# A change to a kernel

A Trainium2 kernel in raw Bass. Each change is traced through the code before it is run; then its result is given, and at the end why.

## The inputs

From the reference program:

~~~python
D_MODEL = 1024
BATCH = 1
SEQ = 256
DEPTH = 2
N_A_LAYERS = DEPTH // 2
N_B_LAYERS = DEPTH - N_A_LAYERS
N_DENSE = (DEPTH + 1) // 2
N_MOE = DEPTH // 2
SSM_WIDTH = D_MODEL
SSM_GROUP = 16
SSM_GROUPS = SSM_WIDTH // SSM_GROUP
SSM_STATE = 64
SSM_CHUNK = 128
DT_MIN = 1e-3
DT_MAX = 1e-1
N_HEADS = 8
QK_NOPE_DIM = 128
QK_ROPE_DIM = 64
V_HEAD_DIM = 128
QK_HEAD_DIM = QK_NOPE_DIM + QK_ROPE_DIM
Q_LORA_RANK = 384
KV_LORA_RANK = 256
ROPE_THETA = 10000.0
Q_BLOCK = 128
SOFTMAX_SCALE = QK_HEAD_DIM ** -0.5
D_FF = 2816
N_EXPERTS = 8
TOP_K = 2
EXPERT_FF = 3584
MOE_BLOCK = 128
NORM_EPS = 1e-6
kernel_name = 'hybrid_s5_mla_moe_yoco'
~~~

The reference program's inputs, by name, type and shape:

~~~text
x: float32 [1, 256, 1024]
c: float32 [1, 1024]
positions: int32 [1, 256]
ada_w: float32 [2, 1024, 6144]
ada_b: float32 [2, 6144]
norm_mix_pre: float32 [2, 1024]
norm_mix_post: float32 [2, 1024]
norm_ffn_pre: float32 [2, 1024]
norm_ffn_post: float32 [2, 1024]
ssm_w_in: float32 [1, 1024, 1024]
ssm_log_step: float32 [1, 64]
ssm_a_re: float32 [1, 64, 64]
ssm_a_im: float32 [1, 64, 64]
ssm_b_re: float32 [1, 64, 64, 16]
ssm_b_im: float32 [1, 64, 64, 16]
ssm_c_re: float32 [1, 64, 16, 64]
ssm_c_im: float32 [1, 64, 16, 64]
ssm_d: float32 [1, 1024]
ssm_w_out: float32 [1, 1024, 2048]
kv_ada_w: float32 [1024, 2048]
kv_ada_b: float32 [2048]
kv_norm: float32 [1024]
mla_w_dkv: float32 [1024, 320]
mla_kv_norm: float32 [256]
mla_w_ukv: float32 [256, 2048]
mla_w_dq: float32 [1, 1024, 384]
mla_q_norm: float32 [1, 384]
mla_w_uq: float32 [1, 384, 1536]
mla_w_o: float32 [1, 1024, 1024]
ffn_w_gu: float32 [1, 1024, 5632]
ffn_w_down: float32 [1, 2816, 1024]
moe_router: float32 [1, 1024, 8]
moe_w_gu: float32 [1, 8, 1024, 7168]
moe_w_down: float32 [1, 8, 3584, 1024]
~~~

## The kernel

This version passes the check below. Parts that the changes do not touch are left out, as marked.

~~~python
import concourse.bass as bass
from concourse import mybir
from contextlib import ExitStack
import numpy as np
FP32 = mybir.dt.float32
FP32R = mybir.dt.float32r
I32 = mybir.dt.int32
U32 = mybir.dt.uint32
ALU = mybir.AluOpType
ACT = mybir.ActivationFunctionType
AX = mybir.AxisListType
P = 128
D = 1024
T = 256
TB = T // P
KD = D // P
BANK = 512
WCOLS = 4096
# ... lines 19 to 25 left out
HEADS, NOPE, ROPE, VD = 8, 128, 64, 128
QLORA, KVLORA = 384, 256
SCALE = float((NOPE + ROPE) ** -0.5)
HALF = ROPE // 2
# ... lines 30 to 32 left out
FG = 256
# ... lines 34 to 44 left out
C_ID, C_MASK, C_TRI, C_ONES, C_IOTA, C_FREQ = 0, 128, 256, 384, 512, 640
# ... lines 46 to 48 left out
V_KVNORM, V_KVLORA, V_QNORM, V_SSMD, V_ADAB, V_C = 64, 72, 74, 77, 85, 197
V_STEP, V_ARE, V_AIM = 205, 237, 269
V_N = 301
A_SHM, A_SCM, A_GM, A_SHF, A_SCF, A_GF, A_KV = 0, 8, 16, 24, 32, 40, 96
# ... lines 53 to 80 left out
def tile_list():
    tiles = [("ada", i, WCOLS) for i in range(4)]
    tiles += [("w_in", i, WCOLS) for i in range(2)]
    tiles += [("ada", i, WCOLS) for i in range(4, ADA_TILES)]
    tiles += [("w_out", i, WCOLS) for i in range(4)]
    tiles += [("ffn_" + kind, g, WCOLS // (1 + (kind == "dn" and 2 * g + 2 > F_GROUPS)))
              for kind, g in tile_order(F_GROUPS)]
# ... lines 88 to 95 stand in the diff
    ctx = ExitStack()
    sems = {}
    def S(name):
        if name not in sems:
            sems[name] = ctx.enter_context(nc.semaphore(name))
        return sems[name]
    at_byte = {}
    def sb(name, cols, dt=FP32, rows=P):
        at_byte[name] = -(-nc.sbuf_base // 32) * 32
        return ctx.enter_context(nc.sbuf_tensor(name, [rows, cols], dt))
    TILES = tile_list()
    N0 = len(TILES)
    AT = {(w, i): n for n, (w, i, _) in enumerate(TILES)}
    SUMMED = [AT["ada", t] for t in DVE_ADA]
    def tile_done(n):
        if n in SUMMED:
            return S("ada_summed"), SUMMED.index(n) + 1
        return S("tile_used"), n + 1 - sum(m < n for m in SUMMED)
    with ctx:
        ring = sb("ring", SLOTS * WCOLS)
        cons = sb("cons", C_N)
        vec = sb("vec", V_N)
        x = sb("x", TB * D)
        xn = sb("xn", TB * D)
        hT = sb("hT", KD * T)
        hsT = sb("hsT", KD * T)
# ... lines 122 to 131 left out
        rope = sb("rope", 2 * TB * HALF)
# ... lines 133 to 140 left out
        s_hi, s_lo = rounded("s_hi", "xn", 0, KD * T), rounded("s_lo", "hsT", 0, KD * T)
        psum = ctx.enter_context(nc.psum_tensor("psum", [P, 8 * BANK], FP32))
        ident = cons[:, C_ID:C_ID + P]
        ones = cons[:, C_ONES:C_ONES + P]
        iota = cons[:, C_IOTA:C_IOTA + P]
        def bank(b, o=0, n=BANK, p0=0, p1=P):
            return psum[p0:p1, b * BANK + o:b * BANK + o + n]
# ... lines 148 to 157 left out
        def cols(ap, o, n=1):
            return ap[:, o:o + n]
        m = Area()
        b_re, b_im, c_re, c_im = (m.take(1024) for _ in range(4))
# ... lines 162 to 167 left out
        tabs = [(m.take(512), m.take(512)) for _ in range(2)]
        turns, mag, cf_re, cf_im = (m.take(PAIRS) for _ in range(4))
# ... lines 170 to 174 left out
        rot = [cols(xn, 0, 1024), cols(xn, 1024, 1024), cols(hsT, 0, 1024)]
        cn_re = cols(hsT, 1024, 1024)
        bb = [cols(hsT, 0, 1024), cols(hsT, 1024, 1024)]
# ... lines 178 to 185 left out
        ckv = m.take(TB * (KVLORA + 2 * ROPE))
        cq = m.take(TB * QLORA)
        ckvT = m.take(2 * T)
        krT = m.take(T)
        cqT = m.take(3 * T)
        kT = m.take(HEADS * T)
        vv = m.take(TB * HEADS * VD)
        qT = m.take(HEADS * T)
        qr = m.take(TB * HEADS * ROPE)
# ... lines 195 to 199 left out
        oT = hsT
# ... lines 201 to 208 left out
        ye_hi, ye_lo = rounded("ye_hi", "hsT", 0, D), rounded("ye_lo", "hsT", D, D)
        xeT = cols(hsT, 0, D)
        acc = hT
# ... lines 212 to 214 left out
        oh1, oh2, msel, gsel, posn = (m.take(TB * 8) for _ in range(5))
        gg = m.take(3 * TB)
        cnt, over, incl, rank, ones8 = (m.take(8) for _ in range(5))
# ... lines 218 to 225 left out
        def tile_wait(eng, n):
            eng.wait_ge(S(f"tile_loaded{n % SLOTS}"), 16 * (n // SLOTS + 1))
        def tile(n, o=0, w=WCOLS):
            return ring[:, (n % SLOTS) * WCOLS + o:(n % SLOTS) * WCOLS + o + w]
        NORMS = {"mix0": 0, "mix0p": 4, "ffn0": 8, "ffn0p": 12, "mix1": 16, "kvl": 20, "ql": 24,
                 "mix1p": 28, "ffn1": 32, "ffn1p": 36}
# ... lines 232 to 238 stand in the diff
        def _(sp):
            sp.dma_start(vec[:, :], a["vec"]).then_inc(S("vec_loaded"), 16)
            sp.dma_start(cons[:, :], a["cons"]).then_inc(S("cons_loaded"), 16)
            sp.dma_start(x[:, :].rearrange("p (b d) -> p b d", b=TB),
                         a["x"].rearrange("(b p) d -> p b d", p=P)).then_inc(S("x_loaded"), 16)
            for n, (w, i, c) in enumerate(TILES):
# ... lines 245 to 247 left out
                if n == AT["w_in", 1]:
# ... lines 249 to 251 left out
            def expert_tiles(j, e):
                for t in range(E_TILES):
                    kind, g = tile_order(E_GROUPS)[t]
                    n = N0 + t
                    sp.wait_ge(S("tile_used"), tile_done(n - SLOTS)[1] + E_TILES * j)
                    src = a["e_gu"][e, g, :, :] if kind == "gu" else a["e_dn"][e, g, :, :]
                    sp.dma_start(tile(n), src).then_inc(S(f"tile_loaded{n % SLOTS}"), 16)
# ... lines 259 to 262 left out
            with sp.Fori(EXPERTS, ITEMS) as j:
# ... lines 264 to 266 left out
                with sp.Else():
                    sp.nop()
# ... lines 269 to 273 left out
        def _(act):
# ... lines 275 to 278 left out
            def squares(tag, src, junk, wait, n, src1=None):
                k = NORMS[tag]
                act.activation(cols(tab_junk, k // 4), cols(ones, 0), ACT.Sqrt)
                act.wait_ge(S(wait) if isinstance(wait, str) else wait, n)
                act.activation(junk, src, ACT.Square, accum_out=cols(stat, k)).then_inc(S("squares"), 1)
                if src1 is not None:
                    act.activation(cols(hsT, D, D), src1, ACT.Square, accum_out=cols(stat, k + 1)
                                   ).then_inc(S("squares"), 1)
                root(tag)
            def normed(tag):
                k = NORMS[tag] + 2
                act.wait_ge(S("rstd"), k // 4 + 1)
                act.activation(cols(xn, D, D), cols(x, D, D), ACT.Copy, scale=cols(stat, k + 1)
                               ).then_inc(S("normed_act"), 1)
            def modulate(turned, scale, shift, dst):
                for k in ACT_SLICES:
                    act.wait_ge(S("turned"), 4 * TURNED.index(turned) + k // 2 + 1)
                    act.activation(cols(dst, k * T, T), bank(k // 2, (k % 2) * T, T), ACT.Identity,
                                   scale=cols(mcol, scale + k), bias=cols(adaC, shift + k)
                                   ).then_inc(S("mod_act"), 1)
            def ada_row(i, t):
                act.wait_ge(*tile_done(AT["ada", t]))
                if i >= 1:
                    act.wait_ge(S("ada_turned"), i)
                act.activation(rowbuf[0:1, :], bank(6 + i % 2, 0, BANK, 0, 1), ACT.Copy).then_inc(S("ada_row"), 1)
            act.wait_ge(S("vec_loaded"), 16)
            act.activation(cact[:, :], cols(vec, V_C, KD), ACT.Silu).then_inc(S("cact"), 1)
            act.wait_ge(S("cons_loaded"), 16)
            squares("mix0", cols(x, 0, D), cols(xn, 0, D), "x_loaded", 16)
            normed("mix0")
            act.wait_ge(S("theta"), 1)
            act.activation(q[4], q[3], ACT.Sin).then_inc(S("theta_sin"), 1)
            act.activation(q[5], q[3], ACT.Sin, scale=0.5).then_inc(S("theta_sin"), 1)
# ... lines 312 to 314 left out
            modulate("mix0", 0, A_SHM, hT)
            act.wait_ge(S("rope_turns"), 1)
            act.activation(cols(rope, 64, 64), rp[0], ACT.Sin, scale=TWO_PI).then_inc(S("rope_tab"), 1)
            act.activation(cols(rope, 0, 64), rp[1], ACT.Sin, scale=TWO_PI).then_inc(S("rope_tab"), 1)
            def tables(k):
# ... lines 320 to 326 left out
                act.activation(sin, ph_a, ACT.Sin, scale=TWO_PI).then_inc(S("table"), 1)
                act.activation(ph_b, ph_a, ACT.Abs).then_inc(S("phase_abs"), 1)
                act.wait_ge(S("phase_abs"), k + 1)
                act.activation(cos, ph_b, ACT.Sin, scale=-TWO_PI, bias=half_pi).then_inc(S("table"), 1)
            tables(0)
            act.wait_ge(S("blocks_loaded"), 16)
            act.activation(c_im, c_im, ACT.Copy, scale=-1.0).then_inc(S("c_negated"), 1)
            act.wait_ge(*tile_done(AT["w_in", 1]))
            for k in ACT_SLICES:
                act.activation(cols(hT, k * T, T), bank(k // 2, (k % 2) * T, T), ACT.Copy).then_inc(S("u_act"), 1)
            act.wait_ge(S("bb_turned"), 4)
            act.activation(bbT[1], psum[:, 6 * BANK:8 * BANK], ACT.Copy).then_inc(S("bbT_im"), 1)
            act.activation(cn_re, c_re, ACT.Copy, scale=-1.0).then_inc(S("c_negated"), 1)
# ... lines 340 to 346 left out
            for k in range(KD):
                act.wait_ge(S("y_skip"), k + 1)
                act.activation(cols(hT, k * T, T), cols(hT, k * T, T), ACT.Gelu_apprx_tanh
# ... lines 350 to 352 left out
                for k_ in range(KD - 1) if k == KD - 2 else [k] if k == KD - 1 else []:
                    act.wait_ge(S("y_gelu"), k_ + 1)
                    act.activation(s_hi[:, k_ * T:(k_ + 1) * T], cols(hT, k_ * T, T), ACT.Copy
                                   ).then_inc(S("s_hi"), 1)
            def split(q0, n, o, quarters, j=0, first=0):
                for i in range(first, quarters):
# ... lines 359 to 363 left out
                    act.activation(w_hi[qn % 4][:, :], tile(n, i * QUARTER, QUARTER), ACT.Copy
                                   ).then_inc(S("w_hi"), 1)
            split(Q_OUT, AT["w_out", 0], 0, 4)
            for i in range(4):
                if i < 3:
                    split(Q_OUT + 4 * (i + 1), AT["w_out", i + 1], 0, 4)
# ... lines 370 to 383 left out
            split(Q_FFN, AT["ffn_gu", 0], 0, 4)
            squares("ffn0", cols(x, 0, D), cols(hsT, 0, D), "residual_pool", 1)
            normed("ffn0")
            act.wait_ge(S("gates"), 2)
            act.activation(cols(zz, 0, D), psum[:, 4 * BANK:6 * BANK], ACT.Copy).then_inc(S("gate_row"), 1)
            modulate("ffn0", 8, A_SHF, hT)
            for k in range(KD):
# ... lines 391 to 395 left out
                act.activation(s_hi[:, k * T:(k + 1) * T], cols(hT, k * T, T), ACT.Copy).then_inc(S("s_hi"), 1)
            def swiglu(tag, blocks_, groups, h_hi, sg, n0, q0, j):
# ... lines 398 to 407 left out
                def silu(g):
                    act.wait_ge(S("quarter_used"), used("gu", g))
                    for b in range(blocks_):
                        if blocks_ == 2:
                            if g >= 1:
                                act.wait_ge(S(tag + "_h"), 2 * g - 1 + b)
                            src, dst = bank(2 * (g % 2) + b, 0, FG), cols(sg, b * FG, FG)
                        else:
                            if g >= 2:
                                act.wait_ge(S(tag + "_h"), g - 1 + j * groups)
                            src, dst = bank(g % 2, 0, FG), cols(sg, (g % 2) * FG, FG)
                        act.activation(dst, src, ACT.Silu).then_inc(S(tag + "_silu"), 1)
                def turned(g):
# ... lines 421 to 423 left out
                    act.activation(h_hi[:, (g % 2) * 2 * wide:(g % 2 + 1) * 2 * wide],
                                   bank(TURN_BANK[blocks_][g % 2], 0, 2 * wide),
                                   ACT.Copy).then_inc(S(tag + "_hi"), 1)
# ... lines 427 to 446 left out
                    if g + 2 == groups and blocks_ == 1:
                        item_tokens(j + 1)
            swiglu("f", TB, F_GROUPS, f_hi, f_sg, AT["ffn_gu", 0], Q_FFN, 0)
            squares("ffn0p", psum[:, 4 * BANK:6 * BANK], cols(hsT, 0, D), "quarter_used", Q_EXP,
# ... lines 451 to 475 stand in the diff
                for h in range(n):
                    sc = cols(sc_, (s % 2) * BANK + h * nk, nk)
                    i = STEP_AT[s] + h
# ... lines 479 to 484 stand in the diff
                act.wait_ge(S("p_turned"), s + 1)
                if s >= 2:
                    act.wait_ge(S("o"), s - 1)
                act.activation(cols(probT, (s % 2) * BANK, BANK), bank(2 + s % 2), ACT.Copy).then_inc(S("pT"), 1)
            squares("mix1p", psum[:, 4 * BANK:6 * BANK], cols(hsT, 0, D), *tile_done(AT["wo", 1]),
                    psum[:, 6 * BANK:8 * BANK])
            squares("ffn1", cols(x, 0, D), cols(xn, 0, D), "residual_pool", 3)
            normed("ffn1")
            modulate("ffn1", 32, 48 + A_SHF, hT)
            act.wait_ge(S("top_gap"), 1)
            act.activation(cols(gg, 0, TB), cols(gg, 0, TB), ACT.Exp).then_inc(S("gap_exp"), 1)
            def item_tokens(j):
                act.wait_ge(S("dispatched"), 2 * j + 1)
                for k in range(KD // 2):
                    act.activation(cols(xeT, k * P, P), psum[:, 6 * BANK + k * P:6 * BANK + (k + 1) * P],
                                   ACT.Identity, scale=cols(mcol, 32 + k), bias=cols(adaC, 48 + A_SHF + k)
                                   ).then_inc(S("xe_act"), 1)
                act.wait_ge(S("xe_act"), 4 * j + 4)
                act.activation(xe_hi[:, 0:BANK], cols(xeT, 0, BANK), ACT.Copy).then_inc(S("xe_hi"), 1)
                act.wait_ge(S("xe_dve"), 4 * j + 4)
                act.activation(xe_hi[:, BANK:D], cols(xeT, BANK, BANK), ACT.Copy).then_inc(S("xe_hi"), 1)
            def gated_result(j):
# ... lines 507 to 509 left out
                act.activation(ye_hi[:, 0:BANK], bank(4), ACT.Copy, scale=gate_s).then_inc(S("ye_hi"), 1)
# ... lines 511 to 513 left out
            with act.Fori(0, ITEMS) as j:
# ... lines 515 to 517 left out
                with act.Else():
                    act.nop()
            gated_result(n_items)
            squares("ffn1p", cols(acc, 0, D), cols(hsT, 0, D), "experts_done", 1)
        @block.gpsimd
        def _(pool):
# ... lines 524 to 547 left out
                for dst, tab, g in products[2:] if k == KD - 1 else products:
                    pool.tensor_tensor(four(dst), wide(tab, shape), four(g), ALU.mult
                                       ).then_inc(S("rotated"), 1)
            for i in range(3):
                pool.wait_ge(S("scaled"), i + 1)
# ... lines 553 to 558 stand in the diff
                for c in range(2):
                    pool.wait_ge(S("xe_hi"), 2 * j + c + 1)
                    pool.tensor_tensor(xe_lo[:, c * BANK:(c + 1) * BANK], cols(xeT, c * BANK, BANK),
                                       xe_hi[:, c * BANK:(c + 1) * BANK], ALU.subtract).then_inc(S("xe_lo"), 1)
            item_tokens(0)
            with pool.Fori(0, ITEMS) as j:
                with pool.If(j < n_items):
                    item_tokens(j + 1)
                with pool.Else():
                    pool.nop()
        @block.vector
        def _(dve):
            chained = [0]
            def link(ins):
                chained[0] += 1
                ins.then_inc(S("dve_chain"), 1)
                dve.wait_ge(S("dve_chain"), chained[0])
            def mean_root(tag, width, src=None, junk=None, meanwhile=lambda: None):
                k = NORMS[tag]
                if src is not None:
                    link(dve.scalar_tensor_tensor(junk, src, 1.0, src, ALU.mult, ALU.mult,
                                                  accum_out=cols(stat, k + 1)))
                if tag in SQUARED:
                    dve.wait_ge(S("squares"), SQUARED[tag])
                dve.tensor_scalar(cols(stat, k + 2, 2), cols(stat, k, 2), 1.0 / width, EPS, ALU.mult, ALU.add
# ... lines 584 to 588 left out
            def normed(tag):
                mean_root(tag, D, cols(x, D, D), cols(xn, D, D))
                dve.tensor_scalar(cols(xn, 0, D), cols(x, 0, D), cols(stat, NORMS[tag] + 2), None, ALU.mult
                                  ).then_inc(S("normed"), 1)
            def latent_normed(tag, src, width, step):
                mean_root(tag, width, cols(src, step, width), cols(xn, 512, width))
                for b in range(TB):
                    dve.tensor_scalar(cols(src, b * step, width), cols(src, b * step, width),
                                      cols(stat, NORMS[tag] + 2 + b), None, ALU.mult).then_inc(S("normed"), 1)
            def modulate(turned, scale, shift, dst):
                for k in DVE_SLICES:
                    dve.wait_ge(S("turned"), 4 * TURNED.index(turned) + k // 2 + 1)
                    dve.tensor_scalar(cols(dst, k * T, T), bank(k // 2, (k % 2) * T, T), cols(mcol, scale + k),
                                      cols(adaC, shift + k), ALU.mult, ALU.add).then_inc(S("mod_dve"), 1)
            def ada_cols(t, n, rows, sums_):
                dve.wait_ge(S("ada_turned"), rows)
                dve.wait_ge(S("sum_turned"), sums_)
                link(dve.tensor_tensor(cols(adaC, 4 * t, 4 * (n - t)), bank(5, t * 4, 4 * (n - t)),
                                       cols(vec, V_ADAB + 4 * t, 4 * (n - t)), ALU.add))
            def gains(dst, scale, gain):
                return dve.scalar_tensor_tensor(cols(mcol, dst, KD), cols(adaC, scale, KD), 1.0, cols(vec, gain, KD),
                                                ALU.add, ALU.mult)
            def residual(tag, src, gate, dst):
                k = NORMS[tag] + 2
                for b in range(TB):
                    ins = dve.scalar_tensor_tensor(cols(dst, b * D, D), src[b], cols(stat, k + b), gate,
# ... lines 615 to 620 left out
            def whole_turns(dst, src, scale):
                link(dve.tensor_scalar(dst, src, scale, MAGIC, ALU.mult, ALU.add))
# ... lines 623 to 627 left out
            def cos_phase(dst, turn):
                link(dve.tensor_scalar(dst, turn, 0.25, None, ALU.is_gt))
                return dve.scalar_tensor_tensor(dst, turn, 0.25, dst, ALU.add, ALU.subtract)
            def exact_exp(src, t1, t2, power, rq):
                whole_turns(t1, src, 1.4426950408889634)
                link(dve.scalar_tensor_tensor(t2, t1, -LN2_1, src, ALU.mult, ALU.add))
# ... lines 634 to 646 left out
            step, are, aim = (cols(vec, V_STEP + i * PAIRS, PAIRS) for i in range(3))
# ... lines 648 to 656 left out
            normed("mix0")
# ... lines 658 to 676 left out
            def ada_sum(i, t, dst):
                n = AT["ada", t]
                tile_wait(dve, n)
# ... lines 680 to 713 left out
            dve.wait_ge(*tile_done(AT["w_in", 1]))
            for k in DVE_SLICES:
                dve.tensor_copy(cols(hT, k * T, T), bank(k // 2, (k % 2) * T, T)).then_inc(S("u_dve"), 1)
            dve.wait_ge(S("bb_turned"), 2)
            dve.tensor_copy(bbT[0], psum[:, 4 * BANK:6 * BANK]).then_inc(S("bbT_re"), 1)
# ... lines 719 to 778 left out
            def split(q0, n, quarters, j=0, first=0, last=True):
# ... lines 780 to 785 left out
                if last:
                    dve.wait_ge(S("w_lo"), q0 + quarters + j * E_QUARTERS)
                    dve.nop().then_inc(S("tile_used"), 1)
            for k in range(KD):
# ... lines 790 to 792 left out
                dve.tensor_tensor(s_lo[:, k * T:(k + 1) * T], cols(hT, k * T, T), s_hi[:, k * T:(k + 1) * T],
                                  ALU.subtract).then_inc(S("s_lo"), 1)
            split(Q_OUT, AT["w_out", 0], 4)
            ada_cols(4, ADA_TILES, ADA_TILES - len(DVE_ADA), len(DVE_ADA))
            for dst, scale, gain in ((8, A_SCF, V_FFNPRE), (16, 48 + A_SCM, V_MIXPRE + 8), (24, A_KV + 8, V_KVNORM),
                                     (32, 48 + A_SCF, V_FFNPRE + 8)):
                gains(dst, scale, gain).then_inc(S("mcols"), 1)
            for i, (g, gain) in enumerate(((A_GM, V_MIXPOST), (A_GF, V_FFNPOST), (48 + A_GM, V_MIXPOST + 8),
                                           (48 + A_GF, V_FFNPOST + 8))):
                dve.tensor_tensor(cols(gcol, i * KD, KD), cols(adaC, g, KD), cols(vec, gain, KD), ALU.mult
                                  ).then_inc(S("mcols"), 1)
            dve.wait_ge(S("mcols"), 8)
            for i in range(4):
                if i < 3:
                    split(Q_OUT + 4 * (i + 1), AT["w_out", i + 1], 4)
# ... lines 808 to 819 left out
            dve.wait_ge(S("gates"), 1)
            residual("mix0p", [cols(zz, b * D, D) for b in range(TB)], psum[:, 6 * BANK:8 * BANK], zz)
            normed("ffn0")
            split(Q_FFN, AT["ffn_gu", 0], 2, last=False)
            modulate("ffn0", 8, A_SHF, hT)
            for k in range(KD):
                dve.wait_ge(S("s_hi"), KD + k + 1)
                dve.tensor_tensor(s_lo[:, k * T:(k + 1) * T], cols(hT, k * T, T), s_hi[:, k * T:(k + 1) * T],
                                  ALU.subtract).then_inc(S("s_lo"), 1)
            split(Q_FFN, AT["ffn_gu", 0], 4, first=2)
# ... lines 830 to 877 left out
                    if g + 2 == groups and blocks_ == 1:
                        item_tokens(j + 1)
            swiglu("f", TB, F_GROUPS, f_h, f_hi, f_lo, f_sg, AT["ffn_gu", 0], Q_FFN, 0)
            y_ = [psum[:, (4 + 2 * b) * BANK:(6 + 2 * b) * BANK] for b in range(TB)]
# ... lines 882 to 889 stand in the diff
                c_, s_ = cols(rope, b * HALF, HALF), cols(rope, 64 + b * HALF, HALF)
                if lead:
                    c_, s_ = (v_.unsqueeze(1).broadcast_to([P, lead, HALF]) for v_ in (c_, s_))
                for dst, u1, u2, f1, f2, op in ((dst1, x1, x2, c_, s_, ALU.subtract), (dst2, x1, x2, s_, c_, ALU.add)):
                    link(dve.tensor_tensor(t1, u1, f1, ALU.mult))
                    link(dve.tensor_tensor(t2, u2, f2, ALU.mult))
                    link(dve.tensor_tensor(dst, t1, t2, op))
            for b in range(TB):
                dve.wait_ge(S("ckr"), b + 1)
                o = b * W3
                link(dve.tensor_copy(cols(ckv, o, KVLORA), bank(b, 0, KVLORA)))
                k1, k2 = o + KVLORA, o + KVLORA + HALF
                turn(cols(ckv, k1, HALF), cols(ckv, k2, HALF), bank(b, KVLORA, HALF), bank(b, KVLORA + HALF, HALF),
                     b, 0, cols(ratmp, 0, HALF), cols(ratmp, HALF, HALF))
                dve.tensor_copy(cols(ckv, o + R, ROPE), cols(ckv, k1, ROPE)).then_inc(S("ckv"), 1)
# ... lines 905 to 914 stand in the diff
            heads = lambda ap, o: ap.rearrange("p (h d) -> p h d", h=HEADS)[:, :, o:o + HALF]
            rt = [cols(xn, i * 256, 256).rearrange("p (h d) -> p h d", h=HEADS) for i in range(2)]
            for b in range(TB):
                dve.wait_ge(S("qr_"), b + 1)
                dst = cols(qr, b * 512, 512)
                turn(heads(dst, 0), heads(dst, HALF), heads(bank(4 + b), 0), heads(bank(4 + b), HALF), b, HEADS,
                     rt[0], rt[1])
                dve.nop().then_inc(S("qr"), 1)
# ... lines 923 to 963 left out
            dve.wait_ge(S("gate_row"), 2)
            residual("mix1p", y_, cols(xn, D, D), hsT)
            normed("ffn1")
            modulate("ffn1", 32, 48 + A_SHF, hT)
            def item_tokens(j):
                dve.wait_ge(S("dispatched"), 2 * j + 2)
                for k in range(KD // 2, KD):
                    dve.tensor_scalar(cols(xeT, k * P, P), psum[:, 6 * BANK + k * P:6 * BANK + (k + 1) * P],
                                      cols(mcol, 32 + k), cols(adaC, 48 + A_SHF + k), ALU.mult, ALU.add
                                      ).then_inc(S("xe_dve"), 1)
            def item_places(j):
                for b in range(TB):
                    col = b * (ITEMS + 1) + j
                    col = slice(col, col + 1) if isinstance(j, int) else bass.ds(col, 1)
                    dve.tensor_scalar(cols(pm, b * P, P), iota, posj[:, col], None, ALU.is_equal
# ... lines 979 to 985 stand in the diff
            iota8 = cols(iota, 0, 8)
            iota8b = iota8.unsqueeze(1).broadcast_to([P, TB, 8])
            for b in range(TB):
                link(dve.max(cols(mx, b * 8, 8), cols(lg, b * 8, 8)))
# ... lines 990 to 1033 left out
            for b in range(TB):
                for dst, src in ((posj, posn), (gj, gsel)):
                    link(dve.tensor_tensor(by_rank(tmp24), by_rank(sel), over_rank(cols(src, b * 8, 8)), ALU.mult))
# ... lines 1037 to 1054 left out
            def add_result(j):
                for i in range(4):
                    dve.wait_ge(S("combined"), 4 * j + i + 1)
                    dve.tensor_tensor(cols(acc, i * BANK, BANK), cols(acc, i * BANK, BANK), bank(COMB[i]),
                                      ALU.add).then_inc(S("added"), 1)
# ... lines 1060 to 1065 stand in the diff
                    dve.memset(tmp8, 0.0)
                with dve.Else():
                    dve.nop()
            gated_result(n_items)
            add_result(n_items)
            dve.nop().then_inc(S("experts_done"), 1)
            mean_root("ffn1p", D, cols(acc, D, D), cols(hsT, D, D))
            dve.wait_ge(S("gates"), 4)
            for b in range(TB):
                k = NORMS["ffn1p"] + 2
                link(dve.scalar_tensor_tensor(cols(acc, b * D, D), cols(acc, b * D, D), cols(stat, k + b),
                                              psum[:, 0:2 * BANK], ALU.mult, ALU.mult))
                dve.tensor_tensor(cols(x, b * D, D), cols(x, b * D, D), cols(acc, b * D, D), ALU.add
                                  ).then_inc(S("result"), 1)
        @block.tensor
        def _(pe):
            def turned(tag, src):
                for k in range(KD):
                    for b in range(TB):
                        if k == 0:
                            pe.wait_ge(*((S("normed"), NORMED[tag]) if b == 0 else
                                         (S("normed_act"), TURNED.index(tag) + 1)))
                        mm = pe.transpose(bank(k // 2, (k % 2) * T + b * P, P), cols(src, b * D + k * P, P), ident)
                    if k % 2:
                        mm.then_inc(S("turned"), 1)
            def ada(i, t):
                n = AT["ada", t]
                if i >= 2:
                    pe.wait_ge(S("ada_row"), i - 1)
                tile_wait(pe, n)
# ... lines 1096 to 1098 left out
                mm.then_inc(S("tile_used"), 1)
# ... lines 1100 to 1107 left out
            def sum_turn(i, src):
                pe.wait_ge(S("ada_summed"), i + 1)
                for c in range(4):
                    mm = pe.matmul(bank(5, DVE_ADA[i] * 4 + c, 1), cols(src, c * P, P), cols(ones, 0),
                                   start=True, stop=True)
                mm.then_inc(S("sum_turned"), 1)
            def modulated(tag):
                pe.wait_ge(S("mod_act"), 4 * MODULATED.index(tag) + 4)
                pe.wait_ge(S("mod_dve"), 4 * MODULATED.index(tag) + 4)
            def gates(i, b0):
                for k in range(KD):
                    mm = pe.matmul(bank(b0 + k // 4, (k % 4) * P, P), cols(gcol, i * KD + k).broadcast_to([P, P]),
                                   ident, start=True, stop=True)
                mm.then_inc(S("gates"), 1)
# ... lines 1122 to 1125 left out
            def up_product(q0, banks, hi, lo, width, j, parts=None):
                for i in range(4):
# ... lines 1128 to 1130 left out
                    for b, bk in enumerate(banks):
                        for c in range(2):
                            k = 2 * i + c
                            x0 = k * width + b * P
# ... lines 1135 to 1138 left out
            turned("mix0", xn)
# ... lines 1140 to 1144 left out
            modulated("mix0")
            n = AT["w_in", 0]
            tile_wait(pe, n)
            tile_wait(pe, n + 1)
            for c in range(KD):
                for k in range(KD):
                    mm = pe.matmul(bank(c // 2, (c % 2) * T, T), tile(n + k // 4, (k % 4) * D + c * P, P),
                                   cols(hT, k * T, T), start=(k == 0), stop=(k == KD - 1))
                    if c == KD - 1 and k in (3, 7):
                        mm.then_inc(S("tile_used"), 1)
            pe.wait_ge(S("mcol0"), 1)
            for i in range(2):
                pe.wait_ge(S("bb"), i + 1)
                for k in range(KD):
                    mm = pe.transpose(bank(4 + 2 * i + k // 4, (k % 4) * P, P), cols(bb[i], k * P, P), ident)
                    if k % 4 == 3:
                        mm.then_inc(S("bb_turned"), 1)
            def v(k):
                if k >= 1:
                    pe.wait_ge(S("v_read"), 4 * k)
                for i in range(2):
                    for j in range(PAIRS_KT):
                        r = slice(32 * j, 32 * j + 32)
                        mm = pe.matmul(bank(j, i * T, T),
                                       bbT[i][r, k * P:(k + 1) * P], hT[r, k * T:(k + 1) * T],
# ... lines 1170 to 1205 left out
            for i in range(4):
                if i == 1:
                    pe.wait_ge(S("mcols"), 8)
                    gates(0, 6)
# ... lines 1210 to 1213 left out
            gates(1, 4)
            turned("ffn0", xn)
            def swiglu(tag, blocks_, groups, x_hi, x_lo, width, h_, h_hi, h_lo, q0, j):
                wide_ = blocks_ * P
                def up(g):
# ... lines 1219 to 1222 left out
                    up_product(q0 + quarters_before(groups, "gu", g),
                               (2 * (g % 2), 2 * (g % 2) + 1) if blocks_ == 2 else (g % 2,), x_hi, x_lo, width, j,
                               KD if blocks_ == 2 and g == 0 else None)
                def turn(g):
                    pe.wait_ge(S(tag + "_h"), blocks_ * (g + 1 + j * groups))
                    if g >= 2:
                        pe.wait_ge(S(tag + "_lo"), g - 1 + j * groups)
                    if blocks_ == 1 and g == 0:
                        pe.wait_ge(S("gate_s"), j + 2)
                    for i in range(2):
                        for b in range(blocks_):
                            mm = pe.transpose(bank(TURN_BANK[blocks_][g % 2], i * wide_ + b * P, P),
                                              cols(h_, ((g % 2) * blocks_ + b) * FG + i * P, P), ident)
                    mm.then_inc(S(tag + "_turned"), 1)
                def down(g):
                    pe.wait_ge(S(tag + "_lo"), g + 1 + j * groups)
                    if blocks_ == 2 and g == 0:
                        pe.wait_ge(S("gate_row"), 1)
# ... lines 1241 to 1254 left out
                turn(0)
                if blocks_ == 1:
                    pe.wait_ge(S("added"), 4 * (j + 1))
                for g in range(groups):
                    if g + 2 < groups:
                        up(g + 2)
                    elif g + 2 == groups and blocks_ == 1:
                        dispatch(j + 1)
                    if g + 1 < groups:
                        turn(g + 1)
# ... lines 1265 to 1285 stand in the diff
                for k in range(2):
# ... lines 1287 to 1320 stand in the diff
                    for k in range(kk):
# ... lines 1322 to 1344 stand in the diff
                    pe.wait_ge(S("score_max"), s - 1)
                for h in range(h0, h0 + 2 * n, 2):
                    dst = bank(s % 2, (h - h0) // 2 * nk, nk)
                    pe.matmul(dst, cols(qT, h * T + blk * P, P), cols(kT, h * T, nk), start=True, stop=False)
                    r = slice(64 * (h % 2), 64 * (h % 2) + 64)
                    mm = pe.matmul(dst, qrT[r, blk * 512 + (h // 2) * P:blk * 512 + (h // 2 + 1) * P],
                                   krT[r, 0:nk], start=False, stop=True)
                mm.then_inc(S("score"), 1)
            def turn_probs(s):
                blk, h0, n, nk = STEPS[s]
                pe.wait_ge(S("probs"), s + 1)
                if s >= 2:
                    pe.wait_ge(S("pT"), s - 1)
                for c in range(BANK // P):
                    mm = pe.transpose(bank(2 + s % 2, c * P, P), cols(sc_, (s % 2) * BANK + c * P, P), ident)
                mm.then_inc(S("p_turned"), 1)
            def attend(s):
# ... lines 1362 to 1365 left out
                for h in range(n):
                    for kb in range(blk + 1):
                        mm = pe.matmul(bank(4 + s % 2, h * P, P), cols(vv, kb * D + (h0 + 2 * h) * VD, VD),
                                       cols(probT, (s % 2) * BANK + (h * (blk + 1) + kb) * P, P),
                                       start=(kb == 0), stop=(kb == blk))
# ... lines 1371 to 1380 stand in the diff
            pe.wait_ge(S("gate_row"), 2)
            tile_wait(pe, n)
            tile_wait(pe, n + 1)
            for b in range(TB):
                for c in range(2):
                    for k in range(KD):
# ... lines 1387 to 1389 left out
                        if b == TB - 1 and c == 1 and k in (3, 7):
                            mm.then_inc(S("tile_used"), 1)
            turned("ffn1", xn)
            modulated("ffn1")
            pe.wait_ge(S("router_loaded"), 16)
            for b in range(TB):
                for k in range(KD):
                    mm = pe.matmul(bank(4, b * 8, 8), cols(hT, k * T + b * P, P), cols(routerW, k * 8, 8),
                                   start=(k == 0), stop=(k == KD - 1))
                mm.then_inc(S("logits"), 1)
# ... lines 1400 to 1406 left out
            def dispatch(j):
                pe.wait_ge(S("places_of_item"), 4 * (j + 1))
                for k in range(KD):
                    for b in range(TB):
                        mm = pe.matmul(psum[:, 6 * BANK + k * P:6 * BANK + (k + 1) * P],
                                       cols(xn, b * D + k * P, P), cols(pm, b * P, P),
# ... lines 1413 to 1415 left out
            def turn_places(j):
                for b in range(TB):
                    pe.transpose(bank(2, b * P, P), cols(pm, b * P, P), ident)
# ... lines 1419 to 1434 left out
            with pe.Fori(0, ITEMS) as j:
# ... lines 1436 to 1438 left out
                with pe.Else():
                    pe.nop()
            gates(3, 0)
# ... lines 1442 to 1444 left out
def column_tiles(w, width):
    k, n = w.shape
    return np.ascontiguousarray(w.reshape(k // P, P, n // width, width).transpose(2, 1, 0, 3)).reshape(
        n // width, P, -1)
# ... lines 1449 to 1454 left out
def lay_out(i):
# ... lines 1456 to 1463 left out
    c[:, C_FREQ:C_FREQ + HALF] = (10000.0 ** (-np.arange(0, ROPE, 2, dtype=np.float64) / ROPE)).astype(np.float32)
# ... lines 1465 to 1481 left out
    ukv = i["mla_w_ukv"].reshape(KVLORA, HEADS, 2, P).transpose(0, 2, 1, 3).reshape(KVLORA, 2 * D)
    uq = i["mla_w_uq"][0].reshape(QLORA, HEADS, NOPE + ROPE)
    return {
        "x": i["x"][0],
        "vec": np.ascontiguousarray(np.concatenate(parts, 1)),
# ... lines 1487 to 1495 left out
        "dkv": row_tiles(i["mla_w_dkv"], D),
        "dq": row_tiles(i["mla_w_dq"][0], D),
        "ukv": row_tiles(ukv, KVLORA),
        "uqn": row_tiles(np.ascontiguousarray(uq[:, :, :NOPE].reshape(QLORA, D)), QLORA),
        "uqr": row_tiles(np.ascontiguousarray(uq[:, :, NOPE:].reshape(QLORA, 512)), QLORA),
# ... lines 1501 to 1515 left out
~~~

## The check

Each version is built for the chip and then run in the instruction-level simulator with its race detector on. The run must end, and the outputs must be finite and agree with the reference within bounds. A version can fail by a data race, a semaphore race, a deadlock, NaN or inf, wrong values, a read of memory that it has not written, or a refusal by the build. The simulator fills memory that was never written with NaN and refuses most reads of bytes that still belong to an earlier tile.

## Change 1, to the kernel above

~~~diff
--- before.py
+++ after.py
@@ -88,8 +88,8 @@
     tiles.append(("dkv", 0, KD * (KVLORA + ROPE)))
     tiles.append(("dq", 0, KD * QLORA))
     tiles.append(("ukv", 0, WCOLS))
+    tiles.append(("uqr", 0, 3 * 512))
     tiles.append(("uqn", 0, 3 * D))
-    tiles.append(("uqr", 0, 3 * 512))
     tiles += [("wo", i, WCOLS) for i in range(2)]
     return tiles
 def build(nc, a, out):
@@ -232,7 +232,7 @@
         SQUARED = {"mix0": 1, "ffn0": 2, "ffn0p": 4, "mix1": 5, "kvl": 6, "ql": 7, "mix1p": 9, "ffn1": 10, "ffn1p": 11}
         NORMED = {"mix0": 1, "ffn0": 2, "mix1": 3, "kvl": 5, "ql": 7, "ffn1": 8}
         TURNED = ["mix0", "ffn0", "mix1", "ffn1"]
-        MODULATED = ["mix0", "ffn0", "mix1", "kv", "ffn1"]
+        MODULATED = ["mix0", "ffn0", "kv", "mix1", "ffn1"]
         RESIDUALS = ["mix0p", "ffn0p", "mix1p", "ffn1p"]
         ACT_SLICES, DVE_SLICES = (0, 1, 4, 5), (2, 3, 6, 7)
         @block.sync
@@ -451,25 +451,27 @@
                     psum[:, 6 * BANK:8 * BANK])
             squares("mix1", cols(x, 0, D), cols(xn, 0, D), "residual_pool", 2)
             normed("mix1")
+            modulate("mix1", 24, A_KV, hsT)
             modulate("mix1", 16, 48 + A_SHM, hT)
-            modulate("mix1", 24, A_KV, hsT)
             W3 = KVLORA + 2 * ROPE
             squares("kvl", cols(ckv, 0, KVLORA), cols(xn, 0, KVLORA), "ckv", 1)
+            squares("ql", cols(cq, 0, QLORA), cols(xn, 0, QLORA), "cq", 1)
             for k in range(2):
                 act.wait_ge(S("ckv_turned"), 1)
                 act.activation(cols(ckvT, k * T, T), bank(2, k * T, T), ACT.Copy, scale=cols(vec, V_KVLORA + k)
                                ).then_inc(S("ckvT"), 1)
-            squares("ql", cols(cq, 0, QLORA), cols(xn, 0, QLORA), "cq", 1)
-            for k in range(3):
-                act.wait_ge(S("cq_turned"), 1)
-                act.activation(cols(cqT, k * T, T), psum[:, 3 * BANK + k * T:3 * BANK + (k + 1) * T], ACT.Copy,
-                               scale=cols(vec, V_QNORM + k)).then_inc(S("cqT"), 1)
-            for i in range(8):
+            def key_or_query(i):
                 act.wait_ge(S("kq"), i + 1)
                 dst = kT if i < 4 else qT
                 act.activation(cols(dst, (i % 4) * 2 * T, 2 * T), bank(i % 2), ACT.Copy).then_inc(S("kq_out"), 1)
-            act.wait_ge(S("gates"), 3)
-            act.activation(cols(xn, D, D), psum[:, 6 * BANK:8 * BANK], ACT.Copy).then_inc(S("gate_row"), 1)
+            for i in range(4):
+                key_or_query(i)
+            for k in range(3):
+                act.wait_ge(S("cq_turned"), 1)
+                act.activation(cols(cqT, k * T, T), psum[:, 2 * BANK + k * T:2 * BANK + (k + 1) * T], ACT.Copy,
+                               scale=cols(vec, V_QNORM + k)).then_inc(S("cqT"), 1)
+            for i in range(4, 8):
+                key_or_query(i)
             def exps(s):
                 blk, h0, n, nk = STEPS[s]
                 act.wait_ge(S("score_max"), s + 1)
@@ -479,6 +481,8 @@
                     act.activation(sc, sc, ACT.Exp, scale=SCALE, bias=cols(smx, 16 + i), accum_out=cols(smx, 32 + i)
                                    ).then_inc(S("score_exp"), 1)
             exps(0)
+            act.wait_ge(S("gates"), 3)
+            act.activation(cols(xn, D, D), psum[:, 6 * BANK:8 * BANK], ACT.Copy).then_inc(S("gate_row"), 1)
             for s in range(len(STEPS)):
                 if s + 1 < len(STEPS):
                     exps(s + 1)
@@ -553,6 +557,8 @@
                 src = (zz, hsT, hsT)[i]
                 pool.tensor_tensor(cols(x, 0, D), cols(x, 0, D), cols(src, 0, D), ALU.add
                                    ).then_inc(S("residual_pool"), 1)
+            pool.wait_ge(S("logits"), 2)
+            pool.memset(acc[:, :], 0.0).then_inc(S("acc_zeroed"), 1)
             pool.wait_ge(S("items_ready"), 1)
             n_items = pool.value_load(reg_i[0:1, 0:1], min_val=EXPERTS, max_val=ITEMS)
             def item_tokens(j):
@@ -882,8 +888,8 @@
             mean_root("ffn0p", D)
             residual("ffn0p", y_, cols(zz, 0, D), hsT)
             normed("mix1")
+            modulate("mix1", 24, A_KV, hsT)
             modulate("mix1", 16, 48 + A_SHM, hT)
-            modulate("mix1", 24, A_KV, hsT)
             W3 = KVLORA + 2 * ROPE
             R = KVLORA + ROPE
             def turn(dst1, dst2, x1, x2, b, lead, t1, t2):
@@ -905,10 +911,10 @@
             latent_normed("kvl", ckv, KVLORA, W3)
             for b in range(TB):
                 dve.wait_ge(S("cq_"), b + 1)
-                dve.tensor_copy(cols(cq, b * QLORA, QLORA), bank(b, 0, QLORA)).then_inc(S("cq"), 1)
+                dve.tensor_copy(cols(cq, b * QLORA, QLORA), bank(4 + b, 0, QLORA)).then_inc(S("cq"), 1)
+            latent_normed("ql", cq, QLORA, QLORA)
             dve.wait_ge(S("ckv_turned"), 1)
             dve.tensor_copy(krT, bank(3, 0, T)).then_inc(S("krT"), 1)
-            latent_normed("ql", cq, QLORA, QLORA)
             for i in range(TB * 2):
                 dve.wait_ge(S("v_kv"), i + 1)
                 dve.tensor_copy(cols(vv, i * BANK, BANK), bank(4 + i)).then_inc(S("vv"), 1)
@@ -979,7 +985,6 @@
                                       ).then_inc(S("places_of_item"), 1)
                     dve.tensor_copy(cols(gate_t, b), gj[:, col]).then_inc(S("places_of_item"), 1)
             dve.wait_ge(S("logits"), 2)
-            link(dve.memset(acc[:, :], 0.0))
             link(dve.memset(ones8, 1.0))
             link(dve.tensor_copy(lg, bank(4, 0, TB * 8)))
             by_block = lambda ap: ap.rearrange("p (b e) -> p b e", b=TB)
@@ -1060,6 +1065,7 @@
                 dve.wait_ge(S("added"), 4 * (j + 1))
             dve.tensor_scalar(pT[:, :], cols(cons, 0, T), 0.0, None, ALU.mult).then_inc(S("pT_e"), 1)
             dve.memset(gate_s, 0.0).then_inc(S("gate_s"), 1)
+            dve.wait_ge(S("acc_zeroed"), 1)
             with dve.Fori(0, ITEMS) as j:
                 with dve.If(j < n_items):
                     swiglu("e", 1, E_GROUPS, e_h, e_hi, e_lo, e_sg, N0, Q_EXP, j)
@@ -1265,21 +1271,16 @@
                     down(g)
             swiglu("f", TB, F_GROUPS, s_hi, s_lo, T, f_h, f_hi, f_lo, Q_FFN, 0)
             turned("mix1", xn)
-            for tag, name, done, width in (("kv", "dkv", "ckr", KVLORA + ROPE), ("mix1", "dq", "cq_", QLORA)):
-                src = hsT if tag == "kv" else hT
+            for tag, src, name, done, width, b0 in (("kv", hsT, "dkv", "ckr", KVLORA + ROPE, 0),
+                                                    ("mix1", hT, "dq", "cq_", QLORA, 4)):
                 n = AT[name, 0]
-                modulated("kv")
-                if tag == "mix1":
-                    pe.wait_ge(S("ckv"), 2)
+                modulated(tag)
                 tile_wait(pe, n)
                 for b in range(TB):
                     for k in range(KD):
-                        mm = pe.matmul(bank(b, 0, width), cols(src, k * T + b * P, P), tile(n, k * width, width),
-                                       start=(k == 0), stop=(k == KD - 1))
+                        mm = pe.matmul(bank(b0 + b, 0, width), cols(src, k * T + b * P, P),
+                                       tile(n, k * width, width), start=(k == 0), stop=(k == KD - 1))
                     mm.then_inc(S(done), 1)
-            pe.wait_ge(S("cq"), 2)
-            for _ in range(2):
-                pe.nop().then_inc(S("tile_used"), 1)
             W3 = KVLORA + 2 * ROPE
             pe.wait_ge(S("normed"), NORMED["kvl"])
             for b in range(TB):
@@ -1287,34 +1288,10 @@
                     pe.transpose(bank(2, k * T + b * P, P), cols(ckv, b * W3 + k * P, P), ident)
                 mm = pe.transpose(bank(3, b * P, P), cols(ckv, b * W3 + KVLORA, P), ident)
             mm.then_inc(S("ckv_turned"), 1)
-            pe.wait_ge(S("normed"), NORMED["ql"])
-            pe.wait_ge(S("krT"), 1)
-            for b in range(TB):
-                for k in range(3):
-                    mm = pe.transpose(psum[:, 3 * BANK + k * T + b * P:3 * BANK + k * T + (b + 1) * P],
-                                      cols(cq, b * QLORA + k * P, P), ident)
-            mm.then_inc(S("cq_turned"), 1)
-            for i in range(8):
-                key = i < 4
-                n = AT["ukv" if key else "uqn", 0]
-                width, kk = (2 * D, 2) if key else (D, 3)
-                src = ckvT if key else cqT
-                if i == 0:
-                    tile_wait(pe, n)
-                    pe.wait_ge(S("ckvT"), 2)
-                if i == 4:
-                    nv = AT["ukv", 0]
-                    pe.wait_ge(S("cqT"), 3)
-                    for b in range(TB):
-                        for c in range(2):
-                            for k in range(2):
-                                mm = pe.matmul(bank(4 + 2 * b + c), cols(ckvT, k * T + b * P, P),
-                                               tile(nv, k * 2 * D + D + c * BANK, BANK), start=(k == 0),
-                                               stop=(k == 1))
-                            mm.then_inc(S("v_kv"), 1)
-                    pe.wait_ge(S("vv"), 4)
-                    pe.nop().then_inc(S("tile_used"), 1)
-                    tile_wait(pe, n)
+            pe.wait_ge(S("cq"), 2)
+            for _ in range(2):
+                pe.nop().then_inc(S("tile_used"), 1)
+            def keys_or_queries(i, n, width, src, kk):
                 if i >= 2:
                     pe.wait_ge(S("kq_out"), i - 1)
                 for h in range(2):
@@ -1322,23 +1299,48 @@
                         mm = pe.matmul(bank(i % 2, h * T, T), tile(n, k * width + (2 * (i % 4) + h) * P, P),
                                        cols(src, k * T, T), start=(k == 0), stop=(k == kk - 1))
                 mm.then_inc(S("kq"), 1)
-            pe.wait_ge(S("kq_out"), 8)
-            pe.nop().then_inc(S("tile_used"), 1)
+            n = AT["ukv", 0]
+            tile_wait(pe, n)
+            pe.wait_ge(S("ckvT"), 2)
+            for i in range(4):
+                keys_or_queries(i, n, 2 * D, ckvT, 2)
+            pe.wait_ge(S("normed"), NORMED["ql"])
+            pe.wait_ge(S("krT"), 1)
+            for b in range(TB):
+                for k in range(3):
+                    mm = pe.transpose(psum[:, 2 * BANK + k * T + b * P:2 * BANK + k * T + (b + 1) * P],
+                                      cols(cq, b * QLORA + k * P, P), ident)
+            mm.then_inc(S("cq_turned"), 1)
+            for b in range(TB):
+                for c in range(2):
+                    for k in range(2):
+                        mm = pe.matmul(bank(4 + 2 * b + c), cols(ckvT, k * T + b * P, P),
+                                       tile(n, k * 2 * D + D + c * BANK, BANK), start=(k == 0), stop=(k == 1))
+                    mm.then_inc(S("v_kv"), 1)
             n = AT["uqr", 0]
             tile_wait(pe, n)
-            for b in range(TB):
+            pe.wait_ge(S("cqT"), 3)
+            for b in range(TB):
+                pe.wait_ge(S("vv"), b + 1)
                 for k in range(3):
                     mm = pe.matmul(bank(4 + b), cols(cqT, k * T + b * P, P), tile(n, k * 512, 512), start=(k == 0),
                                    stop=(k == 2))
                 mm.then_inc(S("qr_"), 1)
+            pe.wait_ge(S("vv"), 4)
+            for _ in range(2):
+                pe.nop().then_inc(S("tile_used"), 1)
+            n = AT["uqn", 0]
+            tile_wait(pe, n)
+            for i in range(4, 8):
+                keys_or_queries(i, n, D, cqT, 3)
             pe.wait_ge(S("qr"), 2)
-            pe.nop().then_inc(S("tile_used"), 1)
             for b in range(TB):
                 for k in range(4):
                     mm = pe.transpose(bank(6 + b, k * P, P), cols(qr, b * 512 + k * P, P), ident)
                 mm.then_inc(S("qr_turned"), 1)
+            pe.wait_ge(S("kq_out"), 8)
+            pe.nop().then_inc(S("tile_used"), 1)
             pe.wait_ge(S("qrT"), 2)
-            gates(2, 6)
             def scores(s):
                 blk, h0, n, nk = STEPS[s]
                 if s >= 2:
@@ -1371,10 +1373,11 @@
                 mm.then_inc(S("o"), 1)
             scores(0)
             scores(1)
+            gates(2, 6)
             for s in range(len(STEPS)):
-                turn_probs(s)
                 if s + 2 < len(STEPS):
                     scores(s + 2)
+                turn_probs(s)
                 attend(s)
             pe.wait_ge(S("oT"), len(STEPS))
             n = AT["wo", 0]
~~~

### Trace

1. The diff in order.
 - Tile list: `uqr` now precedes `uqn`.
 - `MODULATED`: "kv" moves to index 2, "mix1" to index 3.
 - ACT: modulate into `hsT` before `hT`. `squares("ql")` comes earlier. `cqT` is read from bank 2 on, between the key and query copies. The gate row copy follows `exps(0)`.
 - Pool: memset of `acc` after `logits`, new semaphore `acc_zeroed`.
 - DVE: the two modulates swap, `cq` is read from banks 4 and 5, `krT` follows the ql norm, the memset goes, and a wait on `acc_zeroed` comes before the item loop.
 - PE: dkv and dq go to banks 0/1 and 4/5 with `modulated(tag)`. Keys, `cq` transposes, values, uqr and uqn are reordered. `gates(2, 6)` follows `scores(1)`, and `scores(s + 2)` precedes `turn_probs(s)`.

2. Tile order. The SP loop walks `TILES`, and PE consumes dkv, dq, ukv, uqr, uqn. `AT` is derived from the list, so names and slots agree. The `tile_used` increments are two after `cq` 2, two after `vv` 4 and one after `kq_out` 8, which makes five for five tiles. The counts match the list.

3. Modulate counts. Each `modulate` gives 4 increments on `mod_act` and 4 on `mod_dve`. After mix0 the value is 4 and after ffn0 it is 8. The first mix1-turned call (`24, A_KV, hsT`) brings 12, the second (`16, 48 + A_SHM, hT`) 16, ffn1 20. `modulated("kv")` waits 4*2+4 = 12, so `hsT` is complete. `modulated("mix1")` waits 16, so `hT` is complete. As input guards both values are right.

4. Is `hsT` free for the earlier write? Pool reads `hsT` columns 0 to 1023 for the second residual. ACT waits `residual_pool` 2 in `squares("mix1")` and later increments `normed_act` to 3. PE waits for `normed_act` 3 at k=0, b=1, before any mix1 increment of `turned`. The first DVE wait in modulate is `turned` 4*2+1+1 = 10, so the DVE write to `hsT` follows Pool through that chain. Closed.

5. Are the PSUM banks 0 to 3 free when dkv starts? `turned("mix1", xn)` fills banks 0 to 3, slice k in bank k//2. Both modulates read them: ACT slices 0, 1, 4, 5 are banks 0 and 2, DVE slices 2, 3, 6, 7 are banks 1 and 3. In the old code both PE passes used `modulated("kv")` with "kv" at index 3, thus 16, which meant both calls had finished reading. Now the first pass waits only for 12.
 After 12, ACT still has to run `bank(0, 0, T)` and `bank(0, 256, T)` for the `hT` call, and DVE still has `bank(1, ...)`. PE meanwhile passes `modulated("kv")`, then `tile_wait` on dkv, which concerns only a DMA, and issues `pe.matmul(bank(b0 + b, 0, width), ...)` with b0=0, b=0, width 320. That overwrites columns 0 to 319 of bank 0, with `start=True` at k=0.

6. Could another wait order these? PE reaches 12 on both semaphores. The thirteenth `mod_act` increment is the end of the ACT read of bank 0 slice 0, and PE does not wait for it before b=0 or b=1. The ACT waits in its second modulate are on `turned`, already satisfied. DVE is the same: slice 2 of bank 1 is read for its thirteenth increment, while PE writes bank 1 for b=1. `modulated` is printed in full and holds only the two waits. So ACT reading bank 0 and PE writing bank 0 are unordered, same bytes and same quadrants. The Trainium skill's PSUM page says such accesses by two engines must be guarded by bank and quadrant, and that the hardware does not stall them. The second modulate starts at just the moment the wait for 12 is met, so overlap is natural whenever dkv is already loaded. This one does not close.

7. dq in banks 4 and 5. The FFN result in banks 4 to 7 was read by ACT squares and the DVE residual before `normed` 3, which `turned("mix1")` awaits. DVE reads `bank(4 + b, 0, QLORA)` after `cq_`, and PE waits `cq` 2 before values overwrite them. Closed.

8. `cq` transposes cover columns 1024 to 1791, banks 2 and 3. Bank 2 was read by ACT for `ckvT`, awaited at 2. Bank 3 was read for `krT`, awaited at 1. ACT reads the same base. uqr writes bank 4 after `vv` 1 and bank 5 after `vv` 2. Those close.

9. Release of uqr. After the uqr matmuls PE waits `vv` 4 and runs two nops on `tile_used`. `vv` 4 concerns values, issued before uqr, so the second nop may fire with the uqr matmuls in flight. The PSUM page of the Trainium skill says a nop increment is not a completion signal. The old code waited for `qr` 2 first. A later DMA into that ring slot is then not ordered with the last uqr reads by this release. SLOTS is left out, so which load lands there is not shown. It is a second exposure of the same kind.

10. Attention order. `scores(s+2)` waits `score_max` s+1, which is step s, and `turn_probs(s-2)` was issued two trips earlier. For s=0, `scores(2)` needs `score_max` 1, given by step 0. PE gives `gates` 3 after `scores(1)`, ACT takes it after `exps(0)`, which needs only step 0's score and max. No cycle appears in the printed lines, though the DVE softmax lines are left out. `gates(2, 6)` follows `qrT` 2, so banks 6 and 7 are drained.

11. Memset. `acc` is `hT`; Pool waits `logits` 2, after the last printed `hT` read, and DVE waits `acc_zeroed` 1 before adding. An SBUF memset is legal on Pool. Closed.

12. Weighing. Step 5 is met first and exists on every schedule, as nothing orders the bank 0 and 1 reads of the second modulate with the dkv matmuls. Step 9 comes later. The forecast is that the race detector reports a data race in PSUM banks 0 and 1.

Verdict before the run: it fails with a data race (chance of passing: 4 in 100).

### Result

The version failed with a data race.

~~~text
PsumBankConflict: PSUM bank conflict (core 0): PE WRITE(psum) and the earlier Activation READ(psum) both use PSUM bank 0, partitions 0-31, and nothing orders them: the earlier instruction is Activation instruction #234 and engine PE is only synchronized with Activation instructions through #232.
Prior Instruction I-1104 : ACT Activation wait:S[turned]>=9 out=[dt.float32@hT_set+256:[[2048, 128], [1, 256]]] in=[dt.float32@psum_set+256:[[4096, 128], [1, 256]], dt.float32@adaC_set+49:[[112, 128], [1, 1]], dt.float32@mcol_set+17:[[40, 128], [1, 1]], 0] func=ActivationFunctionType.Identity  update:S[mod_act]++1
Current Instruction I-5915 :  PE Matmult wait:S[tile_loaded2]>=128 out=[dt.float32@psum_set:[[4096, 128], [1, 320]]] in=[dt.float32@ring_set+8192:[[28672, 128], [1, 320]], dt.float32@hsT_set:[[2048, 128], [1, 128]]] start_tensor_calc=True stop_tensor_calc=False tile_size=(128, 128) tile_position=(0, 0) 
~~~

## Trying a fix

Steps 5 and 6: `I-1104` is slice 1 of the second modulate, reading bank 0, while `I-5915` is the first dkv matmul. PE knows ACT through #232; the read is #234. Banks 6 and 7 keep the early start. Step 9's uqr release is mended by awaiting `qr` 2.

~~~diff
--- before.py
+++ after.py
@@ -904,8 +904,8 @@
                 dve.wait_ge(S("ckr"), b + 1)
                 o = b * W3
-                link(dve.tensor_copy(cols(ckv, o, KVLORA), bank(b, 0, KVLORA)))
+                link(dve.tensor_copy(cols(ckv, o, KVLORA), bank(6 + b, 0, KVLORA)))
                 k1, k2 = o + KVLORA, o + KVLORA + HALF
-                turn(cols(ckv, k1, HALF), cols(ckv, k2, HALF), bank(b, KVLORA, HALF), bank(b, KVLORA + HALF, HALF),
-                     b, 0, cols(ratmp, 0, HALF), cols(ratmp, HALF, HALF))
+                turn(cols(ckv, k1, HALF), cols(ckv, k2, HALF), bank(6 + b, KVLORA, HALF),
+                     bank(6 + b, KVLORA + HALF, HALF), b, 0, cols(ratmp, 0, HALF), cols(ratmp, HALF, HALF))
                 dve.tensor_copy(cols(ckv, o + R, ROPE), cols(ckv, k1, ROPE)).then_inc(S("ckv"), 1)
             latent_normed("kvl", ckv, KVLORA, W3)
@@ -1272,5 +1272,5 @@
             swiglu("f", TB, F_GROUPS, s_hi, s_lo, T, f_h, f_hi, f_lo, Q_FFN, 0)
             turned("mix1", xn)
-            for tag, src, name, done, width, b0 in (("kv", hsT, "dkv", "ckr", KVLORA + ROPE, 0),
+            for tag, src, name, done, width, b0 in (("kv", hsT, "dkv", "ckr", KVLORA + ROPE, 6),
                                                     ("mix1", hT, "dq", "cq_", QLORA, 4)):
                 n = AT[name, 0]
@@ -1328,6 +1328,5 @@
                 mm.then_inc(S("qr_"), 1)
             pe.wait_ge(S("vv"), 4)
-            for _ in range(2):
-                pe.nop().then_inc(S("tile_used"), 1)
+            pe.nop().then_inc(S("tile_used"), 1)
             n = AT["uqn", 0]
             tile_wait(pe, n)
@@ -1335,4 +1334,5 @@
                 keys_or_queries(i, n, D, cqT, 3)
             pe.wait_ge(S("qr"), 2)
+            pe.nop().then_inc(S("tile_used"), 1)
             for b in range(TB):
                 for k in range(4):
~~~

Banks 6 and 7 are drained before `normed` 3, and `normed` 5 orders the DVE reads of dkv before the values overwrite them. The wait for 16 before dq guards the later writes to banks 0 to 3. The ring still gets five releases, in tile order. The remaining risk is the attention order: a left-out DVE line may rely on `turn_probs(s)` preceding `scores(s + 2)`. Chance of passing: 77 in 100.

The patched version failed with a data race.

~~~text
RaceCondition: Single-core race (core 0)
READ(work) without proper synchronization with prior op WRITE(work) which is DVE instruction #674, but this READ is only synchronized with DVE instructions through #670.
Prior Instruction I-3194 : DVE TensorCopy wait:S[cq_]>=2 out=[dt.float32@work_set+1152:[[14000, 128], [1, 384]]] in=[dt.float32@psum_set+2560:[[4096, 128], [1, 384]]]  update:S[cq]++1
Current Instruction I-3195 : DVE TensorScalarPtr out=[dt.float32@xn_set+512:[[2048, 128], [1, 384]], dt.float32@stat_set+25:[[40, 128], [1, 1]]] in=[dt.float32@work_set+1152:[[14000, 128], [1, 384]], 1, dt.float32@work_set+1152:[[14000, 128], [1, 384]]] op0=AluOpType.mult reverse0=False op1=AluOpType.mult reverse1=False apply_transpose=False is_tensor_scalar_addr=False is_scalar_tensor_tensor=True is_tensor_tensor_scan=False negate_second_output=False  update:S[dve_chain]++1
~~~

### A second try, on top of the first

The bank conflict is gone, and a race that it hid shows. `I-3194` is DVE's copy into the second block of `cq`, DVE #674; `I-3195` squares that block in `mean_root("ql")`, while DVE has waited only through its own #670. Before the change DVE waited `ckv_turned` 1 in between, and PE sent that only after waiting `cq` 2. The change moved `latent_normed("ql")` ahead of that wait and let the `ckv` transposes run before `cq` 2, so both halves of the guard went. One Vector instruction reading what the last one wrote needs a wait or an explicit drain. DVE must wait `cq` 2 before the norm, which also covers the in-place scaling. ACT waits `cq` 1 for block 0, and PE's `ckv` reads follow `normed` 5, so neither shares the slip.

~~~diff
--- before.py
+++ after.py
@@ -913,4 +913,5 @@
                 dve.wait_ge(S("cq_"), b + 1)
                 dve.tensor_copy(cols(cq, b * QLORA, QLORA), bank(4 + b, 0, QLORA)).then_inc(S("cq"), 1)
+            dve.wait_ge(S("cq"), 2)
             latent_normed("ql", cq, QLORA, QLORA)
             dve.wait_ge(S("ckv_turned"), 1)
~~~

Both `cq` copies precede the wait in DVE's own stream, and they are its only printed increments, so 2 is reached and no deadlock arises. The wait orders each copy before the squares and the scaling. The move of dkv to banks 6 and 7 held up to this point. What remains is the attention order, whose DVE lines are left out and may need `turn_probs(s)` before `scores(s + 2)`. Chance of passing: 77 in 100.

The patched version passed the check.

The pass confirms that the four mended parts hold together: dkv in banks 6 and 7, its DVE reads, the `cq` wait and the later uqr release. It was not run on a chip. Both reported races are cured, and the early dkv start is kept. The release hunk was tested by no run alone; it gives up freeing uqr's slot before the uqn products. By the code, a wait for `qr_` 2 before the two nops would also serve.

## Why change 1 failed

The deciding rule, from the message and the PSUM page of the Trainium skill, is that two engines on one bank and quadrant need an ordering. In the passing kernel "kv" stood at index 3 of `MODULATED`, and the wait for 16 covered both modulates.

By that page a chip is exposed too: an overlap raises `PSUM_COLLISION` and corrupts reads, and an early matmul replaces values still to be read (not run).

The second fault falls under the Vector engine page's rule: program order does not make a read safe after a write by the same engine. A wait or an explicit drain has to stand between them.

The trace in hindsight. The forecast was right. Steps 5 and 6 decided it and hold: a wait for 12 instead of 16, bank 0, width 320. The message prints the bank and the width; the 12 is counted from the code.

Step 7 closed the `cq` move too narrowly. It followed the PSUM banks that the copies read and not the SBUF block that they write. The second run showed that gap, and the patched version closes it.

Step 9's early `tile_used` release is mended in the patched version, but no run reported it: the first stopped earlier, and the second already had the mend. That race is shown by the code only. The bank 1 pair with DVE is likely, not named by a message. Steps 9 and 10 leaned on left-out lines and said so; step 10's attention order, which both forecasts named as the remaining risk, passed the check as it stood.

To carry over. When passes that share one PSUM source are reordered and a counted wait is lowered, check that it still covers every reader of the banks written next, besides the producer of the operand. When a reader moves ahead of a cross-engine wait, check what else ordered it after its own engine's write.
